# A change to a kernel

A Trainium2 kernel in raw Bass. Each change is traced through the code before it is run; then its result is given, and at the end why.

## The inputs

From the reference program:

~~~python
D_MODEL = 1024
BATCH = 1
SEQ = 512
DEPTH = 2
PLE_DIM = 256
D_FF = 2816
HEAD_DIM = 64
QBLK = 128
NUM_BUCKETS = 32
MAX_DISTANCE = 128
NEG = -1e30
FORCE = 1e6
EPS = 1e-6
NSA_HEADS = 6
NSA_KV_HEADS = 2
NSA_GROUP = NSA_HEADS // NSA_KV_HEADS
CMP_BLOCK = 32
CMP_STRIDE = 16
CMP_HIDDEN = 256
SLC_BLOCK = 64
N_SELECT = 16
WINDOW = 512
DIFF_HEADS = 4
DIFF_QK_DIM = HEAD_DIM // 2
HGRN_HEADS = 6
HGRN_KEY_DIM = 64
HGRN_VAL_DIM = 64
HGRN_CHUNK = 64
NSA_WIDTH = NSA_HEADS * HEAD_DIM
KV_WIDTH = NSA_KV_HEADS * HEAD_DIM
DIFF_WIDTH = DIFF_HEADS * HEAD_DIM
HGRN_WIDTH = HGRN_HEADS * HGRN_VAL_DIM
HGRN_KEY_WIDTH = HGRN_HEADS * HGRN_KEY_DIM
MIX_WIDTH = NSA_WIDTH + DIFF_WIDTH + HGRN_WIDTH
N_BIAS_HEADS = NSA_HEADS + DIFF_HEADS
IN_SIZES = (NSA_WIDTH, KV_WIDTH, KV_WIDTH, KV_WIDTH, KV_WIDTH, KV_WIDTH, KV_WIDTH, NSA_HEADS * 3,
            DIFF_WIDTH, DIFF_WIDTH, DIFF_WIDTH,
            HGRN_KEY_WIDTH, HGRN_KEY_WIDTH, HGRN_WIDTH, HGRN_WIDTH)
~~~

The reference program's inputs, by name, type and shape:

~~~text
x: float32 [1, 512, 1024]
p: float32 [2, 1, 512, 256]
rel_bias: float32 [32, 10]
hgrn_lb_logits: float32 [2, 384]
ffn1_norm: float32 [2, 1024]
ffn1_w_gate: float32 [2, 1024, 2816]
ffn1_w_up: float32 [2, 1024, 2816]
ffn1_w_down: float32 [2, 2816, 1024]
mix_norm: float32 [2, 1024]
w_in: float32 [2, 1024, 3474]
w_out: float32 [2, 1024, 1024]
nsa_q_norm: float32 [2, 64]
nsa_k_norm: float32 [2, 3, 64]
nsa_cmp_pos: float32 [2, 2, 32, 64]
nsa_cmp_w1: float32 [2, 2, 2048, 256]
nsa_cmp_w2: float32 [2, 2, 256, 64]
diff_q_norm: float32 [2, 32]
diff_k_norm: float32 [2, 32]
diff_lambda: float32 [2, 4, 32]
diff_subln: float32 [2, 64]
hgrn_out_norm: float32 [2, 64]
ffn2_norm: float32 [2, 1024]
ffn2_w_gate: float32 [2, 1024, 2816]
ffn2_w_up: float32 [2, 1024, 2816]
ffn2_w_down: float32 [2, 2816, 1024]
ple_norm: float32 [2, 1024]
ple_w_gate: float32 [2, 1024, 1024]
ple_w_proj: float32 [2, 256, 1024]
ple_post_norm: float32 [2, 1024]
~~~

## The kernel

This version passes the check below. Parts that the changes do not touch are left out, as marked.

~~~python
import math
from contextlib import ExitStack
import numpy as np
import concourse.bass as bass
from concourse import mybir
from concourse.alu_op_type import AluOpType as ALU
ACT = mybir.ActivationFunctionType
AX = mybir.AxisListType
F32 = mybir.dt.float32
F32R = mybir.dt.float32r
U32 = mybir.dt.uint32
P = 128
D_MODEL, SEQ, DEPTH, PLE_DIM, D_FF = 1024, 512, 2, 256, 2816
# ... lines 14 to 20 left out
CPAD = 32
# ... lines 22 to 45 left out
CONST = {}
for _name, _n in (("ident", 128), ("ones", 128), ("sum64", 128), ("sum32", 128), ("half", 2), ("quarter", 4),
                  ("cmask", QT * 2 * CPAD), ("live", 1), ("eps", 1), ("one", 1)):
    CONST[_name] = (_at, _n)
# ... lines 50 to 61 left out
NORMED = ["sk", "wk", "nq0", "nq1", "nq2", "dk0", "dk1", "dq0", "dq1"]
Z_SLOT = {name: n % 3 for n, name in enumerate(TILES[8:])}
assert [Z_SLOT[f"hg{p}"] for p in range(3)] == [0, 1, 2]
GROUP_OF = {"C": TILES[0:8], "A": ["nq0", "nq1", "nq2", "sk", "wk", "dk0", "dk1"],
            "B": ["hg0", "hg1", "dq0", "hg2", "dq1"]}
NAT = {"C": 402, "A": 512}
STEPS = {"C": 12}
NAT_SLOTS = 8
FIRST_SLOT, LAST_SLOT = 9, 26
def slot_parts():
    names, n = GROUP_OF["A"][:-1], LAST_SLOT - FIRST_SLOT + 1
    units = [(name, k) for name in names for k in range(KT)]
    parts, last = {}, {}
    for s in range(n):
        for name, k in units[len(units) * s // n:len(units) * (s + 1) // n]:
            parts.setdefault(FIRST_SLOT + s, {}).setdefault(name, []).append(k)
            last[name] = FIRST_SLOT + s
    for s, ks in ((27, [0, 1]), (28, [2, 3]), (29, [4])):
        parts[s] = {GROUP_OF["A"][-1]: ks}
    return parts, last
PARTS, LAST_PART = slot_parts()
# ... lines 83 to 88 stand in the diff
LOADED = (0, 1, 2, 5, 6, 7)
HALVED = 4
MIXED_AT = {5: (0, 1, 5), 6: (6, 7), 7: (2,)}
SHARED = ((1, 0), (1, 1), (1, 2), (1, 3), (0, 3))
W1_SLOTS = 3
W1_LOADS = [len(range(b, 8, W1_SLOTS)) for b in range(W1_SLOTS)]
CMP_PART_AT = {0: 2, 1: 3, 2: 3, 3: 4, 4: 5, 5: 6, 6: 7, 7: 8}
def chunk_order():
    order = []
    for name in ("ffn1", "mix", "ffn2"):
        if name == "mix":
            for group in "CAB":
                nat = [("nat" + group, c) for c in range(4)] if group in NAT else []
                own = [(tile,) for tile in GROUP_OF[group]]
                order += nat + own if group == "A" else own + nat
            order += [("wout_early", dt) for dt in range(KT)] + [("wout_late", h) for h in range(4)]
            continue
        for ft in range(FT):
            order += [(name + "_gate", ft), (name + "_up", ft)]
        for dt in range(KT):
            order += [(name + "_down", dt, third) for third in range(3)]
# ... lines 110 to 113 left out
CHUNK = {key: n for n, key in enumerate(CHUNKS)}
# ... lines 115 to 135 left out
class Counts:
    def __init__(self, nc, ctx, known):
        self.nc, self.ctx, self.known, self.layer = nc, ctx, known, 0
        self.sems, self.n, self.seen, self.bank, self.frees, self.slot = {}, {}, {}, {}, {}, {}
        for kind in known.get("kinds", ()):
# ... lines 141 to 145 left out
    def tick(self, kind, *key, frees=None, layer=None):
        key = (self.layer if layer is None else layer, *key)
        self.n[kind] = self.n.get(kind, 0) + 1
        assert (kind, *key) not in self.seen, (kind, *key)
        self.seen[(kind, *key)] = self.n[kind]
        if frees is not None:
            content = (self.layer, frees)
            assert content not in self.frees, content
            self.frees[content] = (kind, *key)
        return self.sem(kind), 1
    def done(self, kind, *key, layer=None):
        if not self.known:
            return self.sem(kind), 1
        return self.sem(kind), self.known["seen"][(kind, self.layer if layer is None else layer, *key)]
    def freed(self, content, layer=None):
        if not self.known:
            return self.sem("any"), 1
        kind, layer, *key = self.known["frees"][(self.layer if layer is None else layer, content)]
        return self.done(kind, *key, layer=layer)
    def facts(self):
        return {"kinds": sorted(k for k in self.sems if k != "any"), "seen": self.seen, "frees": self.frees,
                "bank": self.bank, "slot": self.slot}
def layers(nc, a, known):
    nc.disable_value_cache = True
    ctx = ExitStack()
    with ctx:
        def sem(name):
            return ctx.enter_context(nc.semaphore(name))
        place = {"at": 16512}
        def sb(name, shape, dt=F32):
            size = int(np.prod(shape[1:])) * 4
            t = nc.alloc_sbuf_tensor_at(name, shape, dt, offset=place["at"])
            place["at"] += (size + 63) // 64 * 64
            assert place["at"] <= 229344, (name, place["at"])
            return t
        x = sb("x_res", [P, KT, SEQ])
# ... lines 182 to 193 stand in the diff
        fg, fu = sb("fg", [P, 2, SEQ]), sb("fu", [P, 2, SEQ])
        embh, embl = sb("embh", [P, 2, SEQ], F32R), sb("embl", [P, 2, SEQ], F32R)
        emb = fg
        place["at"] = region + (P - region) % 2048
        emby = sb("emby", [P, KT, SEQ])
        rb2 = sb("rb2", [P, SEQ])
        pg = sb("pg", [P, 2, SEQ])
        place["at"] = region
        mixed = sb("mixed", [P, KT, SEQ])
        gates = sb("gates", [P, QT, 18])
        z = sb("z", [P, 3, SEQ])
        zs, rn = sq, [sb("rn", [P, SEQ]), acc]
        kc, vc = sb("kc", [P, 2 * CPAD]), sb("vc", [P, P])
        group_a = place["at"]
        q = sb("q", [P, 3, SEQ])
        kk = sb("kk", [P, 2, SEQ])
        vv = sb("vv", [P, QT, 4, P])
        dk, dq = sb("dk", [P, 2, SEQ]), sb("dqt", [P, 2, SEQ])
        biasB = sb("biasB", [P, DIFF_HEADS, SEQ])
        hgrn0 = place["at"]
        ckv_at = hgrn0 - 4 * 2 * SEQ
        place["at"] = group_a
# ... lines 216 to 222 left out
        assert place["at"] <= ckv_at
        place["at"] = ckv_at
        ckv = sb("ckv", [P, 2, SEQ])
        place["at"] = ckv_at
        cp = sb("cp", [P, 12, 2 * CPAD])
        place["at"] = hgrn0
# ... lines 229 to 232 left out
        gate0 = place["at"]
# ... lines 234 to 236 left out
        place["at"] = gate0
        ta, tb, tc = sb("ta", [P, SEQ]), sb("tb", [P, SEQ]), sb("tc", [P, SEQ])
        place["at"] = hgrn0
# ... lines 240 to 242 left out
        assert place["at"] <= gate0 + 4 * (2 * 6 * P + QT * 3 * P)
        place["at"] = hgrn0 + (P - hgrn0) % 2048
        mh, ml = sb("mixed_hi", [P, len(LATE), SEQ], F32R), sb("mixed_lo", [P, len(LATE), SEQ], F32R)
        place["at"] = 229344 - 4 * (2 * LINE + 16)
# ... lines 247 to 253 left out
        def const_(name):
            at, n = CONST[name]
            return const[:, at:at + n]
# ... lines 257 to 287 left out
        tick, done, freed = counts.tick, counts.done, counts.freed
# ... lines 289 to 300 left out
        def slot_of(name):
            return known["slot"][(counts.layer, name)] if known else 0
        def source(key, layer):
# ... lines 304 to 308 left out
            if key[0] == "wout_early":
                w = a["wout"][layer, key[1]]
                return bass.AP(w.tensor, w.offset, [[WIDE, P], [LOADED[3] * P, 2], [1, 3 * P]])
# ... lines 312 to 315 left out
        with nc.Block() as block:
            @block.sync
            def _(sp):
# ... lines 319 to 321 left out
                def load_ends(layer):
                    for n, name in enumerate(ENDS):
# ... lines 324 to 326 left out
                for c, (layer, key) in enumerate(EVERY):
# ... lines 328 to 353 left out
            def _(pool):
                nc.gpsimd.memset(tab[BUCKETS:BUCKETS + 1, :], NEG).then_inc(tab_ready, 1)
                for layer in range(DEPTH):
# ... lines 357 to 360 left out
                    nc.gpsimd.memset(kc[:], 0.0).then_inc(*tick("zeros", "kc"))
                    nc.gpsimd.memset(vc[:], 0.0).then_inc(*tick("zeros", "vc"))
                    nc.gpsimd.memset(w2c[:], 0.0).then_inc(*tick("zeros", "w2c"))
                    for p in range(3):
                        for lev in range(LEVELS):
# ... lines 366 to 376 left out
                            for which, operand in ((0, hf[:, p, :]), (1, hq[:, p, :])):
                                nc.gpsimd.tensor_tensor(
                                    o.rearrange(cut, two=2, l=size)[:, :, which, :],
                                    e.rearrange(cut, two=2, l=size)[:, :, which, :],
                                    operand.rearrange(cut, two=2, l=size)[:, :, which, :],
                                    ALU.mult).then_inc(*tick("decayed", g, which))
                    for c, (own, key) in enumerate(EVERY):
                        if own == layer and key in ON_GPSIMD:
                            n = chunk_width(key)
                            pool.wait_ge(*done("weights_hi", c, layer="all"))
                            nc.gpsimd.tensor_tensor(wl[:, c % SLOTS, 0:n], raw[:, c % SLOTS, 0:n],
                                                    wh[:, c % SLOTS, 0:n], ALU.subtract).then_inc(
                                                        *tick("weights_lo_pool", c, layer="all"))
            @block.tensor
            def _(pe):
# ... lines 392 to 409 left out
                def chunk(key):
                    c, n = counts.layer * NCHUNKS + CHUNK[key], chunk_width(key)
                    pe.wait_ge(*done(low_half(c), c, layer="all"))
                    return wh[:, c % SLOTS, 0:n], wl[:, c % SLOTS, 0:n]
                def from_x(key, stage=None, at=None, order=tuple(range(KT)), read=False):
                    out = take(key, 0, at)
                    h, l = chunk(key)
                    for k in order:
                        if stage:
                            pe.wait_ge(*done("x_lo", stage, k))
                        ks = slice(k * P, (k + 1) * P)
                        mm = three(out[:], h[:, ks], l[:, ks], xh[:, k, :], xl[:, k, :], k == order[0],
                                   k == order[-1])
                        if read and k < KT - 1:
                            mm.then_inc(*tick("x_read", k))
                    mm.then_inc(*tick("product", key))
                def sum_squares(name):
                    out = take(("squares", name))
                    pe.wait_ge(const_in, 16)
                    pe.wait_ge(*done("squares_added", name, KT - 1))
                    nc.tensor.matmul(out[:], const_("ones"), acc[:], start=True,
# ... lines 431 to 438 stand in the diff
                        if ft:
                            from_x((name + "_gate", ft))
                        else:
                            from_x((name + "_gate", ft), name)
                        if ft == 1:
                            sum_squares(name)
                        from_x((name + "_up", ft))
                    for dt in range(KT):
                        out = take((name + "_down", dt), 0)
                        for third, (lo, hi) in enumerate(THIRDS):
                            key = (name + "_down", dt, third)
                            h, l = chunk(key)
                            for f in range(lo, hi):
                                if dt == 0:
                                    pe.wait_ge(*done("h_lo", name, f))
                                fs = slice((f - lo) * P, (f - lo + 1) * P)
                                mm = three(out[:], h[:, fs], l[:, fs], ffh[:, f, :], ffl[:, f, :], f == 0,
                                           f == FT - 1)
                            if third < 2:
                                mm.then_inc(*tick("product", key))
                        mm.then_inc(*tick("product", key))
                nat_outs = {}
                def project(group, step):
                    names = GROUP_OF[group]
                    if step < len(names):
# ... lines 464 to 467 left out
                        if name == TILES[1]:
                            out = take("turned")
                            pe.wait_ge(*done("factor", "mix"))
                            for t in range(QT):
                                ts = slice(t * P, (t + 1) * P)
                                mm = nc.tensor.transpose(out[:, ts], rb[:, ts], const_("ident"))
# ... lines 474 to 486 left out
                    if 0 < step <= len(names) and names[step - 1] in NORMED:
                        name = names[step - 1]
                        head_squares(name, "sum32" if name[0] == "d" else "sum64")
                def level(p, lev):
# ... lines 491 to 507 left out
                    for n, (to, m, o, s, t, w) in enumerate(parts):
# ... lines 509 to 516 left out
                def hgrn_values(p):
                    out = take(("hgrn", p), 0, 0 if p == 2 else None)
# ... lines 519 to 548 left out
                def tile_part(name, ks):
                    if ks[0] == 0:
                        opened[name] = (take((name,), 0, 1 if name in TILE_AT.values() else None), *chunk((name,)))
# ... lines 552 to 557 left out
                def hgrn():
                    for slot in range(3 * (LEVELS + 1)):
                        p, lev = slot // (LEVELS + 1), slot % (LEVELS + 1) - 1
# ... lines 561 to 563 left out
                        if p and lev == 0:
                            head_squares(("hgrn", p - 1), "sum64")
                        if slot < NAT_SLOTS:
                            natural_half(slot // 2, slot % 2)
                        for name, ks in PARTS.get(slot, {}).items():
                            tile_part(name, ks)
                        for name in tiles_after(slot, 2):
                            head_squares(name, "sum32" if name[0] == "d" else "sum64")
# ... lines 572 to 609 left out
                def group_c():
                    for step in range(STEPS["C"]):
# ... lines 612 to 616 left out
                        if step == 8:
                            head_squares("kc", "sum64", 2 * CPAD)
# ... lines 619 to 625 left out
                def compressed_scores():
                    pe.wait_ge(*done("kc"))
                    pe.wait_ge(*done("normed", "nq2", 0))
                    for part, rs in enumerate(((0, 1), (2,))):
                        out = take(("cmp_scores", part))
                        for n, (r, i) in enumerate((r, i) for r in rs for i in range(QT)):
                            mm = nc.tensor.matmul(out[:, n * 2 * CPAD:(n + 1) * 2 * CPAD],
                                                  q[:, r, i * P:(i + 1) * P], kc[:], start=True, stop=True)
                        mm.then_inc(*tick("cmp_scores", part))
                def turn_compressed():
                    pe.wait_ge(*done("cmp_probs"))
                    for r in range(3):
                        out = take(("cmp_turn", r), 2)
                        for i in range(QT):
                            mm = nc.tensor.transpose(out[0:2 * CPAD, i * P:(i + 1) * P], cp[:, r * QT + i, :],
                                                     const_("ident"))
# ... lines 642 to 661 left out
                def transposes(u, parts=(0, 1, 2)):
                    for part in parts:
                        js = ((0,), (1,), (2, 3))[part]
                        if u < HALVED:
                            pair = [take(("t", u, h, part), 2) for h in range(2)]
                            to = 0
                            for g in range(NSA_KV):
                                pe.wait_ge(*done("probs_scaled", u, g, QT - 1))
                                for j in js:
                                    for i in range(j, QT):
                                        at = row0(i) + j * P
                                        first = nc.tensor.transpose(pair[0][:, to:to + HEAD],
                                                                    probs[u % 2][g][0:HEAD, at:at + P],
                                                                    const_("ident")[0:HEAD, 0:HEAD])
                                        second = nc.tensor.transpose(pair[1][:, to:to + HEAD],
                                                                     probs[u % 2][g][HEAD:P, at:at + P],
                                                                     const_("ident")[HEAD:P, HEAD:P])
# ... lines 679 to 682 left out
                        for g in range(2 if u < NSA_HEADS else 1):
# ... lines 684 to 686 left out
                            for j in js:
                                for i in range(j, QT):
                                    at = row0(i) + j * P
                                    mm = nc.tensor.transpose(out[:, to:to + P], probs[u % 2][g][:, at:at + P],
                                                             const_("ident"))
# ... lines 692 to 694 left out
                def values(u):
# ... lines 696 to 712 left out
                    else:
                        d = u - NSA_HEADS
                        t = d // 2
                        if d % 2 == 0:
                            outs[3 + t] = take(("diff", t), 0, 2 * ((3 + t) % 2))
# ... lines 718 to 736 left out
                def attention():
                    scores(0, 0)
                    tile_part(TILE_AT[-1], [5, 6])
# ... lines 740 to 742 left out
                    tile_part(TILE_AT[-1], [7])
                    head_squares(("hgrn", 2), "sum64", which=2)
                    for u in range(MAPS + 1):
                        if u and u in TILE_AT:
                            transposes(u - 1, (0, 1))
                            tile_part(TILE_AT[u], [0, 1, 2, 3])
# ... lines 749 to 756 left out
                        if u == 0:
                            tile_part(TILE_AT[u], [0, 1, 2, 3])
# ... lines 759 to 762 left out
                        if u in TILE_AT:
                            tile_part(TILE_AT[u], [4, 5, 6, 7])
                        if TILE_AT.get(u - 1) in NORMED:
                            head_squares(TILE_AT[u - 1], "sum32", which=2)
                        if u == MAPS - 1:
                            head_squares(("diff", 0), "sum64", which=2)
                        for dt in OUT_AT.get(u, ()):
                            out_early(dt)
                def products_out():
                    head_squares(("diff", 1), "sum64", which=2)
                    out_early(KT - 1)
                    for dt in range(KT):
# ... lines 775 to 778 left out
                        for n, k in enumerate(LATE):
# ... lines 780 to 794 left out
                for layer in range(DEPTH):
# ... lines 796 to 798 left out
                    hgrn()
# ... lines 800 to 819 left out
            def _(act):
# ... lines 821 to 835 left out
                                             ACT.Copy).then_inc(*tick("weights_hi", c, layer="all"))
                        at["hi"] += 1
                def split_x(stage, gain, k):
                    nc.scalar.activation(xh[:, k, :], x[:, k, :], ACT.Identity, bias=0.0,
                                         scale=col(gain, k)).then_inc(*tick("x_hi", stage, k))
                def square(norm, k, operand):
                    n = (counts.layer * len(NORMS) + NORMS.index(norm)) * KT + k
                    if n >= 2:
                        m = n - 2
                        before, m = m // (KT * len(NORMS)), m % (KT * len(NORMS))
                        act.wait_ge(*done("squares_added", NORMS[m // KT], max(m % KT, 1), layer=before))
                    nc.scalar.activation(sq[:, k % 2, :], operand,
                                         ACT.Square).then_inc(*tick("squared", norm, k))
                def factor(name, out):
                    log_tables()
                    act.wait_ge(*done("squares", name))
                    nc.scalar.activation(out, bank_of(("squares", name))[:], ACT.Ln, bias=const_("eps"),
                                         scale=1.0 / D_MODEL).then_inc(
                                             *tick("factor_ln", name, frees=("squares", name)))
                    act.wait_ge(*done("factor_ln", name))
                    nc.scalar.activation(out, out, ACT.Exp, scale=-0.5).then_inc(*tick("factor", name))
# ... lines 857 to 867 stand in the diff
                    k = norm_order.index(name)
                    out = rn[k % 2][:, 0:n]
                    act.wait_ge(*done(*key))
                    if k >= 2:
                        act.wait_ge(*done(*NORM_READER[norm_order[k - 2]]))
                    nc.scalar.activation(out, bank_of(key)[:, 0:n], ACT.Ln, bias=const_("eps"),
                                         scale=1.0 / width).then_inc(*tick("head_ln", name, frees=key))
                    act.wait_ge(*done("head_ln", name))
                    nc.scalar.activation(out, out, ACT.Exp, scale=-0.5).then_inc(*tick("head_factor", name))
                def ffn(name, nxt, gain):
                    for ft in range(FT + 1):
                        at["logs"] = at["logs"] and ft == 0
                        if ft < FT:
                            c = CHUNK[(name + "_gate", ft)]
                            split(c + AHEAD)
                            if ft == 0:
                                split(c + 1 + AHEAD)
                                factor(name, rb[:])
                            act.wait_ge(*done("gate_scaled", name, ft))
                            nc.scalar.activation(fg[:, ft % 2, :], fg[:, ft % 2, :],
# ... lines 888 to 917 left out
                def project(group, step):
                    names = GROUP_OF[group]
                    if step < len(names):
# ... lines 921 to 924 left out
                        if name in NORMED:
# ... lines 926 to 929 left out
                    if 0 < step <= len(names) and names[step - 1] in NORMED:
# ... lines 931 to 949 left out
                def forget_gate(p):
# ... lines 951 to 959 left out
                    nc.scalar.activation(ta[:], ta[:], ACT.Ln,
                                         bias=const_("one")).then_inc(*tick("forget", p, 2))
# ... lines 962 to 966 left out
                    nc.scalar.activation(tb[:], tb[:], ACT.Ln,
                                         bias=const_("one")).then_inc(*tick("forget", p, 5))
# ... lines 969 to 992 left out
                def far_scores(p, lev):
                    parts = ((0, 0, 1), (5, 1, 2)) if lev == 7 else ((1, 0, 2), (3, 2, 4))
                    for hh in range(2):
# ... lines 996 to 1001 left out
                        for n, (to, lo, hi) in enumerate(parts):
# ... lines 1003 to 1006 left out
                def hgrn_square(p):
                    act.wait_ge(*done("hgrn_values", p))
                    head_square(("hgrn", p), bank_of(("hgrn", p))[:])
# ... lines 1010 to 1016 left out
                def hgrn():
                    log_tables()
                    for p in range(3):
                        for lev in range(-1, LEVELS):
                            g = p * LEVELS + lev
                            slot = g + p + 1
# ... lines 1023 to 1026 left out
                            if p and lev == 1:
                                head_factor(("hgrn", p - 1), HEAD)
                            for name in tiles_after(slot, 3):
# ... lines 1030 to 1032 left out
                            if slot < NAT_SLOTS and slot % 2 == 0:
                                split(CHUNK[("natA", slot // 2)] + AHEAD)
                            if slot in (NAT_SLOTS, NAT_SLOTS + 1):
                                natural_values(((0, 1), (2, 3))[slot - NAT_SLOTS])
                            for name, ks in PARTS.get(slot, {}).items():
                                if ks[0] == 0:
                                    split(CHUNK[(name,)] + AHEAD)
                            for name in tiles_after(slot, 1):
# ... lines 1041 to 1080 left out
                def group_c():
                    load_compression()
                    for step in range(STEPS["C"]):
                        if step == 10:
                            cmp_gelu(1)
                        for k in W1_LOAD_AT.get(step, ()):
# ... lines 1087 to 1097 left out
                        if step == 7:
                            act.wait_ge(*done("kc_raw"))
                            head_square("kc", kc[:], 2 * CPAD)
                        if step == 8:
                            head_factor("kc", HEAD, 2 * CPAD)
# ... lines 1103 to 1139 left out
                def attention():
                    for u in range(MAPS + 1):
# ... lines 1142 to 1146 left out
                        if u == MAPS - 1:
                            act.wait_ge(*done("values_used", MAPS - 3))
                            head_square(("diff", 0), bank_of(("diff", 0))[:])
# ... lines 1150 to 1153 left out
                        if u == 0:
                            exponentials(u, (3,))
                            head_factor(("hgrn", 2), HEAD)
                        if TILE_AT.get(u - 2) in NORMED:
                            head_factor(TILE_AT[u - 2], DIFF_QK)
                        if u in TILE_AT:
                            split(CHUNK[(TILE_AT[u],)] + AHEAD)
# ... lines 1161 to 1180 left out
                        for k in MIXED_AT.get(u, ()):
                            mixed_hi(k)
                        if TILE_AT.get(u - 1) in NORMED:
                            act.wait_ge(*done("scaled", TILE_AT[u - 1]))
                            head_square(TILE_AT[u - 1], zt(TILE_AT[u - 1]))
# ... lines 1186 to 1188 left out
                        if u == MAPS:
                            head_factor(("diff", 0), HEAD)
                            mixed_hi(3)
                    act.wait_ge(*done("values_used", MAPS - 1))
                    head_square(("diff", 1), bank_of(("diff", 1))[:])
                    split(CHUNK[("wout_early", 6)] + AHEAD)
                    head_factor(("diff", 1), HEAD)
# ... lines 1196 to 1225 left out
                for layer in range(DEPTH):
                    counts.layer = layer
                    norm_order.clear()
# ... lines 1229 to 1242 left out
                    hgrn()
# ... lines 1244 to 1270 left out
            def _(dve):
                at = {"lo": 0}
                def split(upto):
                    upto = min(counts.layer * NCHUNKS + upto, len(EVERY) - 1)
                    while at["lo"] <= upto:
# ... lines 1276 to 1281 left out
                        nc.vector.tensor_tensor(wl[:, c % SLOTS, 0:n], raw[:, c % SLOTS, 0:n],
                                                wh[:, c % SLOTS, 0:n], ALU.subtract).then_inc(
                                                    *tick("weights_lo", c, layer="all"))
                        at["lo"] += 1
                def split_x(stage, gain, k):
                    dve.wait_ge(*done("x_hi", stage, k))
                    nc.vector.scalar_tensor_tensor(out=xl[:, k, :], in0=x[:, k, :], scalar=col(gain, k),
                                                   in1=xh[:, k, :], op0=ALU.mult,
                                                   op1=ALU.subtract).then_inc(*tick("x_lo", stage, k))
                def add_square(norm, k):
                    if k == 0:
                        return
                    dve.wait_ge(*done("squared", norm, k))
                    if k == 1:
                        if norm != NORMS[0]:
                            dve.wait_ge(*done("squares", NORMS[NORMS.index(norm) - 1]))
                        elif counts.layer:
                            dve.wait_ge(*done("squares", NORMS[-1], layer=counts.layer - 1))
                        ins = nc.vector.tensor_tensor(acc[:], sq[:, 0, :], sq[:, 1, :], ALU.add)
                    else:
                        dve.wait_ge(*done("squares_added", norm, k - 1))
                        ins = nc.vector.tensor_tensor(acc[:], acc[:], sq[:, k % 2, :], ALU.add)
                    ins.then_inc(*tick("squares_added", norm, k))
                def link(ins):
                    at["link"] = at.get("link", 0) + 1
                    ins.then_inc(*tick("link", at["link"]))
                    dve.wait_ge(*done("link", at["link"]))
                def small_exponents():
                    V = nc.vector
                    if counts.layer == 0:
                        dve.wait_ge(const_in, 16)
                        ident = const_("ident")
                        V.tensor_tensor(sm("fold", 0, HEAD), ident[:, 0:HEAD], ident[:, HEAD:P],
                                        ALU.add).then_inc(*tick("fold"))
                    dve.wait_ge(params_in[counts.layer], 32)
                    V.tensor_scalar(sm("gq"), col("nq"), HEAD ** -0.5, None, ALU.mult).then_inc(*tick("gains", 0))
                    V.tensor_scalar(sm("gdq"), col("dq"), DIFF_QK ** -0.5, None,
                                    ALU.mult).then_inc(*tick("gains", 1))
                    V.tensor_scalar(sm("gsub"), col("subln"), col("sub0"), None,
                                    ALU.mult).then_inc(*tick("gains", 5))
                    lam = col("lam", 0, 128).rearrange("p (a b d) -> p a b d", a=2, b=2)
                    l2 = sm("lam2", 0, 64).rearrange("p (a d) -> p a d", a=2)
                    V.tensor_tensor(sm("max", 0, 3), col("lb", 0, 3), col("lb", 3, 3),
                                    ALU.max).then_inc(*tick("gains", 6))
                    link(V.tensor_tensor(l2, lam[:, :, 0, :], lam[:, :, 1, :], ALU.mult))
                    V.tensor_reduce(sm("e", 6, 2), l2, AX.X, ALU.add).then_inc(*tick("gains", 7))
                    V.tensor_tensor(sm("e", 0, 3), col("lb", 0, 3), sm("max", 0, 3),
                                    ALU.subtract).then_inc(*tick("gains", 8))
                    V.tensor_tensor(sm("e", 3, 3), col("lb", 3, 3), sm("max", 0, 3),
                                    ALU.subtract).then_inc(*tick("exponents"))
                def small_logarithms():
                    V = nc.vector
                    dve.wait_ge(*done("exponentials"))
                    link(V.tensor_tensor(sm("nlam"), sm("e", 7), sm("e", 6), ALU.subtract))
                    V.tensor_scalar(sm("nlam"), sm("nlam"), col("lam0"), None,
                                    ALU.subtract).then_inc(*tick("gains", 9))
                    link(V.tensor_tensor(sm("tot", 0, 3), sm("e", 0, 3), sm("e", 3, 3), ALU.add))
                    link(V.reciprocal(sm("rec", 0, 3), sm("tot", 0, 3)))
# ... lines 1340 to 1342 left out
                    link(V.tensor_tensor(sm("lb", 0, 3), sm("lb", 0, 3), sm("e", 0, 3), ALU.subtract))
# ... lines 1344 to 1351 left out
                def ffn(name, nxt, gain):
                    for ft in range(FT + 2):
# ... lines 1354 to 1364 left out
                        if ft >= 2:
                            f = ft - 2
                            dve.wait_ge(*done("h_hi", name, f))
                            nc.vector.tensor_tensor(ffl[:, f, :], fu[:, f % 2, :], ffh[:, f, :],
                                                    ALU.subtract).then_inc(*tick("h_lo", name, f))
# ... lines 1370 to 1385 left out
                    for dt in range(KT):
# ... lines 1387 to 1396 left out
                        if name == "ffn2" and dt == 3:
                            for k in range(2):
                                dve.wait_ge(*done("emb_hi", k))
                                nc.vector.tensor_tensor(embl[:, k, :], emb[:, k, :], embh[:, k, :],
                                                        ALU.subtract).then_inc(*tick("emb_lo", k))
# ... lines 1402 to 1405 left out
                def normed(name):
# ... lines 1407 to 1419 left out
                    for n, (out, gain) in enumerate(outs):
                        key = ("normed", name, n - len(outs) + 1)
                        nc.vector.scalar_tensor_tensor(out=out, in0=zz, scalar=gain,
                                                       in1=rn[slot_of(name) % 2][:], op0=ALU.mult,
                                                       op1=ALU.mult).then_inc(*tick(*key))
                def project(group, step):
# ... lines 1426 to 1454 left out
                    if 0 < step <= len(names) and names[step - 1] in NORMED:
                        normed(names[step - 1])
                def forget_gate(p, half):
# ... lines 1458 to 1460 left out
                    if half == 0:
                        dve.wait_ge(*done("forget", p, 2))
                        link(V.scalar_tensor_tensor(out=tb[:], in0=f, scalar=0.0, in1=ta[:], op0=ALU.min,
                                                    op1=ALU.subtract))
                        V.tensor_tensor(f, tb[:], f, ALU.subtract).then_inc(*tick("log_input", p))
                        V.tensor_scalar(tc[:], tb[:], lb, la, ALU.add, ALU.max).then_inc(*tick("log_max", p))
                        V.tensor_scalar(tb[:], tb[:], lb, la, ALU.add,
                                        ALU.subtract).then_inc(*tick("log_gap", p))
# ... lines 1469 to 1475 left out
                    for t in range(QT):
                        ts = slice(t * P, (t + 1) * P)
                        V.tensor_tensor_scan(cum[:, p, ts], const_("ones"), tc[:, ts], 0.0, ALU.mult,
# ... lines 1479 to 1482 left out
                def exponents(g):
# ... lines 1484 to 1493 left out
                    V.tensor_tensor(e[:, :, 0, :], ref, c[:, :, 0, :],
                                    ALU.subtract).then_inc(*tick("exponent", g, 0))
                    V.tensor_tensor(e[:, :, 1, :], c[:, :, 1, :], ref,
                                    ALU.subtract).then_inc(*tick("exponent", g, 1))
                def keep(p, lev):
                    V = nc.vector
                    for hh in range(2):
# ... lines 1501 to 1503 left out
                        if lev < 0:
                            dve.wait_ge(*done("hgrn_same", p, hh))
                            if p:
                                dve.wait_ge(*done("hgrn_values", p - 1))
                            eye = const_("ident")[:, None, :].broadcast_to([P, QT, P])
                            ins = V.tensor_tensor(out, src, eye, ALU.mult)
                        else:
                            dve.wait_ge(*done("hgrn_scores", p * LEVELS + lev, hh))
                            dve.wait_ge(*done("near_scores", p, lev - 1, hh))
                            dve.wait_ge(masks_in, 16)
                            m = lmask[:, lev, :].bitcast(U32)[:, None, :].broadcast_to([P, QT, P])
                            ins = V.copy_predicated(out, m, src)
                        ins.then_inc(*tick("near_scores", p, lev, hh, frees=key))
                def branch_gates():
                    V = nc.vector
                    dve.wait_ge(*done("gate_exp"))
                    link(V.tensor_scalar(gates[:], gates[:], 1.0, None, ALU.add))
                    link(V.reciprocal(gates[:], gates[:]))
                    link(V.tensor_scalar(gates[:, 0, 0:18:3], gates[:, 0, 0:18:3], const_("live"), None,
                                         ALU.mult))
                def hgrn():
# ... lines 1525 to 1530 stand in the diff
                                compressed_scores()
                            if lev < 7:
                                keep(p, lev)
                            if p and lev == 1:
# ... lines 1535 to 1541 stand in the diff
                                split(CHUNK[("natA", slot // 2)] + AHEAD)
                            for name, ks in PARTS.get(slot, {}).items():
                                if ks[0] == 0:
                                    split(CHUNK[(name,)] + AHEAD)
                            for name in tiles_after(slot, 3):
# ... lines 1547 to 1552 stand in the diff
                                                   in1=rn[slot_of(key) % 2][:], op0=ALU.mult, op1=ALU.mult).then_inc(
                                                       *tick(kind, n, frees=key))
                def cmp_windows(kv):
                    V = nc.vector
                    dve.wait_ge(shift_in[kv], 64 * (counts.layer + 1))
                    if kv:
                        dve.wait_ge(*done("cmp_part", 3))
                    src = bass.AP(c2, kv * 2 * SEQ, [[4 * SEQ, P], [2, PAIRS], [SEQ, 2], [CMP_STRIDE, NCMP]])
                    pos = col("pos", kv * PAIRS, PAIRS)
                    pos = pos[:, :, None].broadcast_to([P, PAIRS, 2 * NCMP])
                    dve.wait_ge(*done("zeros", "w2c"))
                    V.tensor_tensor(w2c[:].rearrange("p m (h n) -> p m h n", h=2)[:, :, :, 0:NCMP], src,
                                    pos.rearrange("p m (h n) -> p m h n", h=2),
                                    ALU.add).then_inc(*tick("windows", kv))
                def group_c():
                    V = nc.vector
                    for step in range(STEPS["C"]):
                        project("C", step)
                        if step == 1:
                            cmp_windows(0)
                        if step == 4:
# ... lines 1574 to 1583 left out
                        if step == 6:
                            dve.wait_ge(*done("cmp_made", 0))
                            o = bank_of(("compressed", 0))
                            kv3 = kc[:].rearrange("p (g n) -> p g n", g=2)[:, :, 0:NCMP]
                            V.tensor_copy(kv3, o[:, 0:2 * CPAD].rearrange("p (g n) -> p g n", g=2)[:, :, 0:NCMP]
                                          ).then_inc(*tick("kc_raw", frees=("compressed", 0)))
                        if step == 9:
                            dve.wait_ge(*done("kc_raw"))
                            dve.wait_ge(*done("head_factor", "kc"))
                            V.scalar_tensor_tensor(out=kc[:], in0=kc[:], scalar=col("nk", 0),
                                                   in1=rn[slot_of("kc") % 2][:, 0:2 * CPAD], op0=ALU.mult,
                                                   op1=ALU.mult).then_inc(*tick("kc"))
# ... lines 1596 to 1606 left out
                def compressed_scores():
                    V = nc.vector
                    mask = const_("cmask")
                    for part, (r0, nr) in enumerate(((0, 2), (2, 1))):
# ... lines 1611 to 1620 left out
                    V.tensor_tensor(flat, flat, sm("cmax", 0, 24)[:, :, None].broadcast_to([P, 24, CPAD]),
                                    ALU.subtract).then_inc(*tick("cmp_minus_max"))
# ... lines 1623 to 1678 left out
                        r, b = u // 2, u % 2
                        first = 3 * r + 1 + b
                        coef = sm("coef", k, 8).rearrange("p (g i) -> p g i", g=NSA_KV)
                        gate = gates[:, :, first:first + 10:9].rearrange("p i g -> p g i")
                        link(V.tensor_tensor(coef, coef, gate, ALU.mult))
                        for g in range(NSA_KV):
                            for i in range(QT):
                                pr = probs[u % 2][g][:, row0(i):row0(i + 1)]
                                V.tensor_scalar(pr, pr, sm("coef", k + 4 * g + i), None,
                                                ALU.mult).then_inc(*tick("probs_scaled", u, g, i))
                        return
                    for i in range(QT):
                        first = probs[u % 2][0][:, row0(i):row0(i + 1)]
                        second = probs[u % 2][1][:, row0(i):row0(i + 1)]
                        dve.wait_ge(*done("dsecond", u, i))
                        V.scalar_tensor_tensor(out=first, in0=first, scalar=sm("coef", k + i), in1=second,
                                               op0=ALU.mult, op1=ALU.add).then_inc(*tick("probs_scaled", u, 0, i))
                def attention():
                    V = nc.vector
                    for u in range(MAPS + 1):
                        if u - 1 >= NSA_HEADS:
# ... lines 1700 to 1705 stand in the diff
                            logits(u, (3,))
                        if u - 1 in TILE_AT:
                            scaled(TILE_AT[u - 1], zt(TILE_AT[u - 1]))
                        if u == 1:
                            evacuate(u - 1, DVE_TURNS[True])
                        if u == 1:
                            out_norm(("hgrn", 2), 7, col("hout"), "hgrn_out", 2)
                        if u in TILE_AT:
                            split(CHUNK[(TILE_AT[u],)] + AHEAD)
                        if TILE_AT.get(u - 2) in NORMED and u < NSA_HEADS:
                            normed(TILE_AT[u - 2])
                        for dt in OUT_AT.get(u - 1, ()):
                            add_early(dt)
                        if u - 1 in OUT_AT:
                            split(CHUNK[("wout_early", OUT_AT[u - 1][-1])] + AHEAD)
                        if u in OUT_AT:
                            split(CHUNK[("wout_early", OUT_AT[u][0])] + AHEAD)
                        if u > 1:
                            evacuate(u - 1, DVE_TURNS[u - 1 < NSA_HEADS])
                        if TILE_AT.get(u - 2) in NORMED and u >= NSA_HEADS:
                            normed(TILE_AT[u - 2])
# ... lines 1727 to 1731 left out
                        for k in MIXED_AT.get(u, ()):
                            mixed_lo(k)
                        if u == MAPS:
                            out_norm(("diff", 0), 3, sm("gsub"), "diff_out", 0)
# ... lines 1736 to 1739 left out
                    out_norm(("diff", 1), 4, sm("gsub"), "diff_out", 1)
# ... lines 1741 to 1764 left out
                def mixed_lo(k):
                    dve.wait_ge(*done("x_hi", "mixed", k))
                    high, low = mixed_split(k)
                    nc.vector.tensor_tensor(low, mixed[:, k, :], high,
                                            ALU.subtract).then_inc(*tick("x_lo", "mixed", k))
# ... lines 1770 to 1777 left out
                for layer in range(DEPTH):
# ... lines 1779 to 1796 left out
                    hgrn()
# ... lines 1798 to 1840 left out
NORM_READER = {**{("hgrn", p): ("hgrn_out", p) for p in range(3)}, **{n: ("normed", n, 0) for n in NORMED},
               "kc": ("kc",), **{("diff", t): ("diff_out", t) for t in range(2)}}
# ... lines 1843 to 1848 left out
def shape_constants():
    c = np.zeros((P, NCONST), np.float32)
    def put(name, value):
        at, n = CONST[name]
# ... lines 1853 to 1856 left out
    put("sum64", p[:, None] // 64 == p[None] // 64)
    put("sum32", p[:, None] // 32 == p[None] // 32)
# ... lines 1859 to 1872 left out
    for lev in range(7):
# ... lines 1874 to 1945 left out
~~~

## The check

Each version is built for the chip and then run in the instruction-level simulator with its race detector on. The run must end, and the outputs must be finite and agree with the reference within bounds. A version can fail by a data race, a semaphore race, a deadlock, NaN or inf, wrong values, a read of memory that it has not written, or a refusal by the build. The simulator fills memory that was never written with NaN and refuses most reads of bytes that still belong to an earlier tile. The race detector takes semaphore waits and drains, with what follows from them, as order. Queue order serves between TensorE's matmuls and transposes, except in the row-tile case below; on another engine it does not order a compute instruction's write after an earlier compute instruction's read, whatever the distance. It also counts as data races, when nothing orders them, two engines on one PSUM bank and 32-partition quadrant, reads included; two matmuls from different row tiles of one tiling mode into one bank and quadrant; and two Pool instructions in which different Q7 cores both read or both write the same 16 partitions, the cores being counted from each operand's start partition. A wait on an engine's compute instruction covers its earlier compute instructions. Most reads of SBUF or PSUM bytes last written under another tensor's name are refused, padding included.

## Change 1, to the kernel above

~~~diff
--- before.py
+++ after.py
@@ -83,6 +83,7 @@
 def tiles_after(slot, distance):
     return [name for name in GROUP_OF["A"][:-1] if LAST_PART[name] + distance == slot]
 MAPS = NSA_HEADS + DIFF_HEADS
+WHOLE_SQUARES = ("kc", ("diff", 0), ("diff", 1))
 TILE_AT = {-1: GROUP_OF["A"][-1], **{u: name for u, name in enumerate(GROUP_OF["B"])}}
 OUT_AT = {6: (0,), 7: (1,), 8: (2, 3), 9: (4, 5), 10: (6,)}
 EARLY, LATE = (0, 1, 5, 6, 7), (2, 3, 4)
@@ -182,12 +183,18 @@
         xh, xl = sb("xh", [P, KT, SEQ], F32R), sb("xl", [P, KT, SEQ], F32R)
         raw = sb("raw", [P, SLOTS, WIDE])
         wh, wl = sb("wh", [P, SLOTS, WIDE], F32R), sb("wl", [P, SLOTS, WIDE], F32R)
+        const_at = place["at"]
         const = sb("const", [P, NCONST])
+        blocks_r = {name: nc.alloc_sbuf_tensor_at(name + "_r", [P, P], F32R, offset=const_at + 4 * CONST[name][0])
+                    for name in ("sum64", "sum32")}
         lmask = sb("lmask", [P, 7, P])
         cols, ends = sb("cols", [P, NCOLS]), sb("ends", [P, DEPTH, len(ENDS) * KT])
         small = sb("small", [P, NSMALL])
         rb, acc = sb("rb", [P, SEQ]), sb("acc", [P, SEQ])
         sq = sb("sq", [P, 2, SEQ])
+        sq_at = place["at"] - 4 * 2 * SEQ
+        zlo = nc.alloc_sbuf_tensor_at("zlo", [P, SEQ], F32R, offset=sq_at)
+        zhi = nc.alloc_sbuf_tensor_at("zhi", [P, SEQ], F32R, offset=sq_at + 4 * SEQ)
         region = place["at"]
         place["at"] = region + (P - region) % 2048
         ffh, ffl = sb("ffh", [P, FT, SEQ], F32R), sb("ffl", [P, FT, SEQ], F32R)
@@ -431,8 +438,15 @@
                                      stop=True).then_inc(*tick("squares", name))
                 def head_squares(name, blocks, n=SEQ, which=1):
                     out = take(("head_squares", name), which)
-                    pe.wait_ge(*done("head_sq", name))
-                    nc.tensor.matmul(out[:, 0:n], const_(blocks), zs[:, slot_of(name) % 2, 0:n], start=True,
+                    if name in WHOLE_SQUARES:
+                        pe.wait_ge(*done("head_sq", name))
+                        nc.tensor.matmul(out[:, 0:n], const_(blocks), zs[:, 0, 0:n], start=True,
+                                         stop=True).then_inc(*tick("head_squares", name))
+                        return
+                    pe.wait_ge(*done("head_sq_hi", name))
+                    nc.tensor.matmul(out[:], blocks_r[blocks][:], zhi[:], start=True, stop=False)
+                    pe.wait_ge(*done("head_sq_lo", name))
+                    nc.tensor.matmul(out[:], blocks_r[blocks][:], zlo[:], start=False,
                                      stop=True).then_inc(*tick("head_squares", name))
                 def ffn(name):
                     for ft in range(FT):
@@ -857,11 +871,13 @@
                 norm_order = []
                 def head_square(name, operand, n=SEQ):
                     k = len(norm_order)
-                    if k >= 2:
-                        act.wait_ge(*done("head_squares", norm_order[k - 2]))
+                    if k >= 1:
+                        act.wait_ge(*done("head_squares", norm_order[k - 1]))
                     norm_order.append(name)
                     counts.slot[(counts.layer, name)] = k
-                    nc.scalar.activation(zs[:, k % 2, 0:n], operand, ACT.Square).then_inc(*tick("head_sq", name))
+                    nc.scalar.activation(zs[:, 0, 0:n], operand, ACT.Square).then_inc(*tick("head_sq", name))
+                    if name not in WHOLE_SQUARES:
+                        nc.scalar.activation(zhi[:], operand, ACT.Square).then_inc(*tick("head_sq_hi", name))
                 def head_factor(name, width, n=SEQ):
                     log_tables()
                     key = ("head_squares", name)
@@ -1525,6 +1541,11 @@
                     for p in range(3):
                         for lev in range(-1, LEVELS):
                             g = p * LEVELS + lev
+                            slot = g + p + 1
+                            for name in tiles_after(slot, 2):
+                                square_low(name)
+                            if p and lev == 0:
+                                square_low(("hgrn", p - 1))
                             if lev >= 0:
                                 exponents(g + 2)
                             if (p, lev) == (2, 3):
@@ -1535,7 +1556,6 @@
                                 out_norm(("hgrn", p - 1), 4 + p, col("hout"), "hgrn_out", p - 1)
                             if (p, lev) == (0, 0):
                                 branch_gates()
-                            slot = g + p + 1
                             for name in tiles_after(slot, 1):
                                 scaled(name, zt(name))
                             if slot < NAT_SLOTS and slot % 2 == 0:
@@ -1547,6 +1567,10 @@
                                 normed(name)
                             if (p, lev) == (2, 7):
                                 compressed_probs()
+                def square_low(name):
+                    dve.wait_ge(*done("head_sq_hi", name))
+                    nc.vector.tensor_tensor(zlo[:], zs[:, 0, :], zhi[:],
+                                            ALU.subtract).then_inc(*tick("head_sq_lo", name))
                 def out_norm(key, tile, gain, kind, n):
                     dve.wait_ge(*done("head_factor", key))
                     nc.vector.scalar_tensor_tensor(out=mixed[:, tile, :], in0=bank_of(key)[:], scalar=gain,
@@ -1700,6 +1724,10 @@
                             diff_coefficients(u - 1)
                         if u < MAPS:
                             logits(u, (0, 1, 2))
+                        if u == 0:
+                            square_low(("hgrn", 2))
+                        if TILE_AT.get(u - 2) in NORMED:
+                            square_low(TILE_AT[u - 2])
                         if u:
                             scale(u - 1)
                         if u < MAPS:
~~~

### Trace

1. The diff, hunk by hunk.
- Hunk 1 adds `WHOLE_SQUARES`, which holds "kc", ("diff", 0) and ("diff", 1).
- Hunk 2 adds `blocks_r`: two F32R tensors `sum64_r` and `sum32_r` of shape [128, 128], placed at `const_at + 4 * CONST[name][0]`, inside `const`. It also adds `zlo` and `zhi`, F32R [128, 512], placed at `sq_at` and `sq_at + 2048`, inside `sq`.
- Hunk 3, TensorE `head_squares`: whole names read `zs[:, 0, 0:n]`. Other names run two matmuls, `blocks_r[blocks]` against `zhi` and then `zlo`, waiting on `head_sq_hi` and `head_sq_lo`.
- Hunk 4, ScalarE `head_square`: the wait moves from `norm_order[k - 2]` to `norm_order[k - 1]`, the square always goes to `zs[:, 0]`, and a second square goes to `zhi` with tick `head_sq_hi`.
- Hunks 5 and 6, VectorE `hgrn`: `slot` is computed earlier, and `square_low` is called for `tiles_after(slot, 2)` and for ("hgrn", p - 1) at `lev == 0`.
- Hunk 7 defines `square_low`: `zlo = zs[:, 0, :] - zhi`, with tick `head_sq_lo`.
- Hunk 8, VectorE `attention`: `square_low` for ("hgrn", 2) at u = 0 and for `TILE_AT[u - 2]` when it is in `NORMED`.

2. Addresses. `sq` is [128, 2, 512] fp32, 4096 bytes per partition, a multiple of 64. So `sq_at = place["at"] - 4096` is the start of `sq`. `zlo` covers bytes 0 to 2047 of it, the same as `sq[:, 0, :]`, which is `zs[:, 0]` since `zs = sq`. `zhi` covers bytes 2048 to 4095, the same as `sq[:, 1, :]`. If `_at` starts at 0, "ident" and "ones" take 128 columns each, "sum64" sits at column 256 (bytes 1024 to 1535 of `const`) and "sum32" at column 384 (bytes 1536 to 2047). Whatever the start, `sum64_r` names exactly the bytes of `const_("sum64")`. The aliases do not move `place["at"]`, so no space is added.

3. Who writes the bytes of `sum64_r` and `sum32_r` under those names? The diff mentions `blocks_r` three times: the allocation and two matmul reads, `nc.tensor.matmul(out[:], blocks_r[blocks][:], zhi[:], start=True, stop=False)` and its partner on `zlo`. The name is new, so no unchanged line can write through it. The values come from `put("sum64", ...)` and `put("sum32", ...)` in `shape_constants`, and the kernel before the change reads them as `const_(blocks)`, a slice of `const`, after `const_in` reaches 16. The load of `const` is left out, but the diff does not touch it, and the old read through `const` passed the check. The bytes are therefore last written under the name `const`. The check refuses most reads of bytes last written under another tensor's name, so the first matmul through `blocks_r` is refused.

4. When is that matmul first issued? Group C calls `head_squares("kc", "sum64", 2 * CPAD)` at step 8. That takes the whole branch with `const_(blocks)` and `zs[:, 0, 0:64]`, which ScalarE wrote as `sq` at step 7, so it is clean. The contents of `TILES[0:8]` are left out. `Z_SLOT`, built from `TILES[8:]`, puts hg0, hg1 and hg2 at slots 0, 1, 2, and all nine `NORMED` names appear in groups A and B. In TensorE `hgrn`, `slot = 10 * p + lev + 1`. At p = 1, lev = 0, slot 11, it calls `head_squares(("hgrn", 0), "sum64")`. The group A tiles come later. With KT = 8 there are 48 units over 18 slots, and nq0's last unit, index 7, falls in s = 2 (units 5 to 7). That is slot 11, so its squares come at slot 13. The first split call is ("hgrn", 0) at slot 11 of layer 0, and it reads `sum64_r`.

5. Can something fail before that read? For ("hgrn", 0), k is 1 after "kc". ScalarE waits on `head_squares` of "kc", writes `zs[:, 0]`, then writes `zhi`. These are different bytes, so the two activations do not conflict. Earlier readers of `sq[:, 1]` are the `add_square` lines of norm "mix". `sum_squares` waits on `squares_added` up to KT - 1, and ScalarE's `factor` waits on `squares`. The line that calls `factor` for "mix" is left out, but TensorE waits on `done("factor", "mix")` in group C, well before. The passing code wrote the same bytes at k = 1 as `zs[:, 1]`, with fewer waits than now, so the write is no less ordered than it was. The first matmul and `square_low` both wait on `head_sq_hi`, and either may run first.

6. Is `square_low` sound? It waits on `head_sq_hi`, which covers the earlier `head_sq` write because a wait on an engine's compute instruction covers its earlier compute instructions. It reads `zs[:, 0, :]`, last written as `sq`, and `zhi`, last written as `zhi`. It writes `zlo` over exactly the bytes of its first input, element for element, within one instruction. The next ScalarE write to `zs[:, 0]` and `zhi` waits on `head_squares` of name k - 1. That tick sits on the second matmul, which waits on `head_sq_lo`, so both VectorE reads and both TensorE reads are complete by then. The names match and the order holds.

7. Does every split name get its `head_sq_lo`? TensorE needs ("hgrn", 0) and ("hgrn", 1) at slots 11 and 21, and VectorE issues them at `p and lev == 0`, the same slots. The six names of `GROUP_OF["A"][:-1]` match through `tiles_after(slot, 2)` on both engines. ("hgrn", 2) is issued at u = 0. `TILE_AT` gives dk1 at -1, dq0 at 2 and dq1 at 4. TensorE calls them at u = 0, 3 and 5, and VectorE issues the low halves at u = 1, 4 and 6. All twelve names are covered.

8. Could the tighter waits close a cycle? In `attention`, TensorE now stops at u = 0 for dk1 until VectorE has passed `logits(1, (0, 1, 2))`. Whether TensorE has issued the scores for u = 1 by then is decided in lines that are left out. No finding is drawn from it, and it lies after slot 11 in any case. At slot 11 the first matmul waits on ScalarE's `head_sq_hi`, issued directly after `head_sq`, which the passing code already waited for there.

9. Are the new operands legal? ScalarE writing F32R matches `xh` in `split_x`, and VectorE writing F32R matches `wl` and `ffl`. Both matmul operands are F32R in SBUF, and the output is 512 fp32 columns, one bank. The pair uses `start=True` then `start=False` on one output, which is a proper group by the Trainium skill, "PSUM — Partial Sum Buffer": the first matmul clears the written-bits and the next one adds. Later `square` calls rewrite both halves as `sq` before `add_square` reads them. On whether the build objects to an F32R operand loaded under an fp32 name, the Trainium skill does not say.

10. Weighing. The fault of step 3 is certain on every schedule. The first matmul of ("hgrn", 0) in layer 0 reads `sum64_r`, whose bytes were last written as `const`. The possible cycle of step 8 comes later and rests on unseen lines, and the printed lines give no ground for a refusal by the build. The forecast is a refused read of memory held under another tensor's name.

Verdict before the run: it reads memory that it has not written, or goes out of bounds (chance of passing: 6 in 100).

### Result

The version read memory that it had not written, or went out of bounds.

~~~text
RuntimeError: Attempt to read data for sbuf tensor sum64_r_56 (id: 13) accessed memory that's potentially conflicting with
  - const_55 (line 178, 
~~~

## Trying a fix

Step 3 found this: the refused `sum64_r_56` is `blocks_r["sum64"]`, the owner `const_55`; the message is cut after "line 178,". A repair that keeps the reads through `blocks_r` must write both blocks under their own names. ScalarE can do so in place before its first square, needing no space or semaphore.

~~~diff
--- before.py
+++ after.py
@@ -441,5 +441,5 @@
                     if name in WHOLE_SQUARES:
                         pe.wait_ge(*done("head_sq", name))
-                        nc.tensor.matmul(out[:, 0:n], const_(blocks), zs[:, 0, 0:n], start=True,
+                        nc.tensor.matmul(out[:, 0:n], blocks_r[blocks][:].bitcast(F32), zs[:, 0, 0:n], start=True,
                                          stop=True).then_inc(*tick("head_squares", name))
                         return
@@ -872,4 +872,8 @@
                 def head_square(name, operand, n=SEQ):
                     k = len(norm_order)
+                    if k == 0 and counts.layer == 0:
+                        act.wait_ge(const_in, 16)
+                        for block in ("sum64", "sum32"):
+                            nc.scalar.activation(blocks_r[block][:], const_(block), ACT.Copy)
                     if k >= 1:
                         act.wait_ge(*done("head_squares", norm_order[k - 1]))
~~~

TensorE waits on `head_sq` of "kc", which covers both earlier ScalarE copies, so every later read finds bytes written as F32R; zeros and ones survive the rounding. The whole squares read the same bytes through a `bitcast`, keeping the name. No space or semaphore is added. Risks are a left-out reader of these blocks through `const` and the possible cycle of step 8, whose score lines are not printed. A pass is more likely than not. Chance of passing: 70 in 100.

The patched version passed the check.

The run confirms that a writer under the new names cures the refusal, and that no cycle or left-out reader stops the simulator; a chip was not run. The bytes keep their 0 and 1 values, so mainly their owner changes. "before its first square" is loose: the copies run at `k == 0` in `head_square`, while `square` runs earlier. VectorE's `small_exponents`, after its `const_in` wait, is another possible place, if TensorE then waits on the copies.

## Why change 1 failed

The check's rule decides the case: most reads of bytes last written under another tensor's name are refused. Before the change, every head-squares matmul read the blocks through `const_(blocks)`, the name under which they were loaded.

The aliased bytes already held the loaded 0 and 1 block matrix, so likely only the checker objects. The patch writes the same values back over them, so it most likely only quiets the check and leaves the results as they were.

The trace in hindsight. Step 3 decided it and holds. The recount holds: columns 256 and 384 if `_at` starts at 0, which is left out; nq0's last unit 7 at slot 11 with squares at 13; ("hgrn", p - 1) at slots 11 and 21; twelve split names. Step 3 rested on the left-out load of `const`, and step 4 on the left-out `TILES[0:8]`; the message fits both, though it names no matmul. Step 9's doubt about an F32R operand loaded under an fp32 name is settled as far as the failing version goes: the build did not refuse it. Step 8's possible cycle is settled for the simulator: the patched version keeps those waits and ends. It also keeps `zlo` and `zhi` over `sq`, as step 6 cleared.

To carry over. When a change adds a tensor at the address of an existing one and reads through it, under another dtype or the same, find the instruction that writes those bytes under the new name and the wait that orders it before the first read. Most reads after that write have to go through the new name until the bytes are written again under the old one; otherwise the new tensor needs its own space.
